# A change to a kernel

A Trainium2 kernel in raw Bass. Each change is traced through the code before it is run; then its result is given, and at the end why.

## The inputs

From the reference program:

~~~python
D_MODEL = 1024
BATCH = 1
SEQ = 1024
DEPTH = 1
CTX_LEN = 256
GRID_W = 64
D_MIX = D_MODEL
D_CONV = D_MIX // 2
D_RWKV = D_MIX - D_CONV
RWKV_HEAD = 64
RWKV_HEADS = D_RWKV // RWKV_HEAD
W_LORA = 64
A_LORA = 64
G_LORA = 128
N_DIR = 2
D_FF = ((8 * D_MODEL // 3 + 127) // 128) * 128
PROJ = 3 * D_CONV + 3 * D_RWKV + W_LORA + A_LORA + G_LORA
RMS_EPS = 1e-6
GN_EPS = 64e-5
DECAY_SCALE = math.exp(-0.5)
HEAD_DIM = 64
FOX_HEADS = 8
SB_HEADS = 4
POOL_GROUPS = 4
POOL_WINDOWS = (2, 4, 8, 16)
POOL_GROUP_DIM = 64
FOX_W = FOX_HEADS * HEAD_DIM
SB_W = SB_HEADS * HEAD_DIM
POOL_W = POOL_GROUPS * POOL_GROUP_DIM
D_MIX_2 = FOX_W + POOL_W + SB_W
Q_BLOCK = 128
EPS = 1e-6
NEG = -1e30
IN_SPLITS = (
    FOX_W, FOX_W, FOX_W, FOX_W,
    FOX_HEADS,
    POOL_W, POOL_W,
    SB_W, SB_W, SB_W, SB_W,
)
D_IN = sum(IN_SPLITS)
_drawn_inputs = setup_inputs
def setup_inputs(seed=0):
    out = dict(first_inputs(seed))
    for name, value in second_inputs(seed + 1).items():
        if name != "x":
            out[name + "_2"] = value
    return out
def setup_inputs(seed=0):
    import zlib
    import numpy as np
    out = dict(_drawn_inputs(seed))
    spreads = {}
    factors = {'ctx': 8.0,
     'c_ctx': 8.0,
     'ada_b': 3.484,
     'rw_w0': 2.736,
     'rw_w_up': 7.157,
     'rw_k_k': 8.0,
     'rw_k_a': 7.414,
     'rw_ln_g': 4.995,
     'rw_ln_b': 8.0,
     'ffn_conv_b': 8.0,
     'norm_g_2': 5.069,
     'q_norm_g_2': 8.0,
     'k_norm_g_2': 8.0,
     'pool_scale_2': 8.0}
    for name, (base, spread) in spreads.items():
        noise = np.random.default_rng([zlib.crc32(name.encode()), seed]).standard_normal(out[name].shape)
        drawn = base * np.exp(spread * noise) if base else spread * noise
        out[name] = __import__('jax').numpy.asarray(drawn.astype(out[name].dtype))
    for name, factor in factors.items():
        out[name] = (out[name] * factor).astype(out[name].dtype)
    return out
~~~

## The kernel

This version passes the check below. Parts that the changes do not touch are left out, as marked.

~~~python
import numpy as np
import concourse.bass as bass
import concourse.mybir as mybir
from contextlib import ExitStack
F32 = mybir.dt.float32
F32R = mybir.dt.float32r
BF16 = mybir.dt.bfloat16
ALU = mybir.AluOpType
ACT = mybir.ActivationFunctionType
P = 128
D = 1024
KD = D // P
SEQ, CTX = 1024, 256
# ... lines 14 to 17 left out
NFF = 22
GRID_W = 64
GRID_H = SEQ // GRID_W
C = 64
# ... lines 22 to 26 left out
BANK = 512
# ... lines 28 to 65 left out
def product(nc, out, w_hi, w_lo, x_hi, x_lo, nk, cols):
    for k in range(nk):
        for n, (w, x) in enumerate(((w_hi, x_hi), (w_hi, x_lo), (w_lo, x_hi))):
            last = nc.tensor.matmul(out, w[:, k, :], x[:, k, cols], start=(k == 0 and n == 0),
                                    stop=(k == nk - 1 and n == 2))
    return last
def projections(nc, d, t):
# ... lines 73 to 79 left out
    MODS, MOD_SLOTS = 32, 4
# ... lines 81 to 107 left out
    before = {name: old for name, old, _ in TILES}
# ... lines 109 to 116 left out
    with ExitStack() as st:
        sem = Sems(nc, st, "b_")
        sb = lambda n, s, dt=F32: st.enter_context(nc.sbuf_tensor("b_" + n, s, dt))
        raw = t["raw_in"]
        with nc.sbuf_tensor("b_ada_in", [P, SLOTS_ADA, NADA], F32) as ada_in:
# ... lines 122 to 126 left out
        gain = sb("gain", [P, 2, KD])
        acc = sb("acc", [P, MOD_SLOTS])
# ... lines 129 to 143 left out
        ps = [st.enter_context(nc.psum_tensor(f"b_ps{n}", [P, BANK], F32)) for n in range(8)]
# ... lines 145 to 150 left out
        h_hi, h_lo = t["h_hi"], t["h_lo"]
# ... lines 152 to 155 left out
        cols = lambda g: slice(GROUPS[g][0], GROUPS[g][0] + GROUPS[g][1])
# ... lines 157 to 170 left out
                sp.wait_ge(sem("made"), job(m, j))
# ... lines 172 to 210 left out
            sp.wait_ge(sem("h_lo"), 3)
# ... lines 212 to 258 left out
                                         pre[x][i][quarter(h, b), :, C // 2 * b:C // 2 * (b + 1)]).then_inc(sem("pb"), 16)
            store_job(m, 5)
            store_conv(m)
            sp.wait_ge(sem("pb"), 256)
# ... lines 263 to 296 left out
                    pe.wait_ge(sem("h_lo"), g + 1)
# ... lines 298 to 430 left out
                act.wait_ge(sem("raw"), 16 * (i + 1))
# ... lines 432 to 452 left out
                        act.wait_ge(sem("made"), job(m, 2 * g + 1))
# ... lines 454 to 475 left out
                    act.wait_ge(sem("made"), job(m, j - 2))
# ... lines 477 to 489 left out
                    act.wait_ge(sem("h_lo"), 3)
# ... lines 491 to 495 left out
                act.wait_ge(sem("gain"), 1)
# ... lines 497 to 501 left out
                a.then_inc(sem("h_hi"), 1)
# ... lines 503 to 616 left out
        def _(pool):
            TT, TS = nc.gpsimd.tensor_tensor, nc.gpsimd.tensor_scalar
# ... lines 619 to 635 left out
                pool.wait_ge(sem("h_hi"), g + 1)
# ... lines 637 to 674 left out
        def _(dve):
            TT, TS, STT = nc.vector.tensor_tensor, nc.vector.tensor_scalar, nc.vector.scalar_tensor_tensor
# ... lines 677 to 716 left out
                TT(ops[:, s, 3, 0:n], kd[:, s, 0:n], pinv[:, s, 0:n], ALU.mult).then_inc(sem("made"), 1)
# ... lines 718 to 720 left out
                    dve.wait_ge(sem("made"), job(n - 1, 2 * g + 1))
# ... lines 722 to 786 left out
                a.then_inc(sem("gain"), 1)
                dve.wait_ge(sem("gain"), 1)
# ... lines 789 to 796 left out
                dve.wait_ge(sem("h_hi"), g + 1)
                dve.wait_ge(sem("full"), g + 1)
                TT(h_lo[:, k0:KD, cols(g)], xin[:, k0:KD, cols(g)], h_hi[:, k0:KD, cols(g)].bitcast(F32),
                   ALU.subtract).then_inc(sem("h_lo"), 1)
# ... lines 801 to 816 left out
            dve.wait_ge(sem("h_hi"), 3)
# ... lines 818 to 883 left out
def scan(nc, d, t):
    DIRS, HEADS = range(2), range(2)
    ROWS = [slice(HEAD * h, HEAD * h + HEAD) for h in HEADS]
    BATCH = 4
# ... lines 888 to 890 left out
    with ExitStack() as st:
        sem = Sems(nc, st, "c_")
        sb = lambda n, s, dt=F32: st.enter_context(nc.sbuf_tensor("c_" + n, s, dt))
# ... lines 894 to 912 left out
        raw = ring("raw", [P, 2, PAIRS, C], 2)
# ... lines 914 to 949 left out
                done = sem(f"w1_raw{n}") if n < 3 else t["ahead"](f"w1_{n}")
# ... lines 951 to 975 left out
                sp.dma_start(nb[:, 0:HB * HB], d["pb"][T].rearrange("x h b n r c -> (x h b n) (r c)")).then_inc(sem("nb"), 16)
# ... lines 977 to 1037 left out
        def _(pe):
            def heads(out, *pairs):
                for q in range(PAIRS):
                    for n, (still, moving) in enumerate(pairs):
                        for rows in ROWS:
                            last = nc.tensor.matmul(out[rows, q], still[rows, q], moving[rows, q],
# ... lines 1044 to 1200 left out
        def _(dve):
            TT, TS, STT = nc.vector.tensor_tensor, nc.vector.tensor_scalar, nc.vector.scalar_tensor_tensor
# ... lines 1203 to 1205 left out
            def chain_y(x, s):
                wait("p_y", x, s + 1 - NCTX)
                wait("yo", 1 - x, 2 * MET - 1 - s - NCTX + 1)
                part = y[:, :, tokens(x, s)]
# ... lines 1210 to 1224 left out
            def tiles(buf, m, row, col):
                n, size = HB // (2 * m), 2 * m * (HB + 1)
                start = row * HB + col
                part = buf[:, 0:n * size].rearrange("p (b z) -> p b z", z=size)
# ... lines 1229 to 1237 left out
            def dots(out, left, right, negate):
# ... lines 1239 to 1242 left out
                for j in range(m):
                    last = TT(cube(term(j)), bc(left[:, :, :, j], 3, m), bc(right[:, :, j], 2, m), ALU.mult)
# ... lines 1245 to 1299 left out
            for s in range(STEPS):
# ... lines 1301 to 1308 left out
                T, part = (s + 6) // BATCH, (s + 6) % BATCH
# ... lines 1310 to 1312 left out
        def _(pool):
# ... lines 1314 to 1318 left out
            for k in range(KD // 2):
# ... lines 1320 to 1322 left out
                nc.gpsimd.tensor_tensor(hc[:, k, 1], hc[:, k, 1].bitcast(F32), hc[:, k, 0].bitcast(F32), ALU.subtract).then_inc(sem("hc_lo"), 1)
            for n in range(3):
# ... lines 1325 to 1327 left out
                nc.gpsimd.tensor_tensor(w1_lo[:, n], w1_raw[:, n % 2], w1_hi[:, n].bitcast(F32), ALU.subtract).then_inc(sem("w1_lo"), 1)
def mix_up(nc, d, t):
    G = range(2)
    CONV = KD // 2
    PLAIN = 2
    ROWS = GRID_H // 2
    cols = lambda g: slice(BANK * g, BANK * (g + 1))
    UP_FIRST = [(0, 0), (1, 0), (0, 1), (1, 1)]
    with ExitStack() as st:
        sem = Sems(nc, st, "e_")
        sb = lambda n, s, dt=F32: st.enter_context(nc.sbuf_tensor("e_" + n, s, dt))
        hc, h2, x1, y = t["hc"], t["h2"], t["x"], t["y"]
# ... lines 1340 to 1342 left out
        with ExitStack() as early:
            at_first = lambda n, s: early.enter_context(nc.sbuf_tensor("e_" + n, s, F32))[:]
# ... lines 1345 to 1347 left out
            g_up, sg = at_first("g_up", [P, CH]), at_first("sg", [P, SEQ])
        raw = sb("raw_up", [P, 2, KD, P])
        main_hi, main_lo = sb("main_hi", [P, 4, CONV, P], F32R), sb("main_lo", [P, 4, CONV, P], F32R)
# ... lines 1351 to 1357 stand in the diff
            whole = [whole0[:], t["whole1"]]
        t_lo_of = sb("t_lo0", [P, KD, BANK], F32R)[:], t["t_lo1"]
        gain = sb("gain", [P, KD])
        means, vars_, gates = (st.enter_context(nc.psum_tensor("e_" + n, [P, 2 * BANK], F32)) for n in ("means", "vars", "gates"))
# ... lines 1362 to 1365 left out
        acc = vars_[:].rearrange("p (h w) -> p h w", w=GRID_W)
        A11, S1, S2, S3, A12, S4, A22 = range(7)
        w_hi = {A11: main_hi[:, 0], S1: main_hi[:, 1], A12: main_hi[:, 2], A22: main_hi[:, 3], S3: late_hi[:, 0], S4: late_hi[:, 1], S2: t["s2_hi"]}
        w_lo = {A11: main_lo[:, 0], S1: main_lo[:, 1], A12: main_lo[:, 2], A22: main_lo[:, 3], S3: late_lo[:, 0], S4: late_lo[:, 1], S2: t["s2_lo"]}
        a_of = {A11: raw[:, 0, 0:CONV], A12: raw[:, 0, CONV:KD], S1: raw[:, 1, 0:CONV], A22: raw[:, 1, CONV:KD]}
        a21 = a_of[S1]
        sums_w = t["sums_w"]
        source = {**{n: a_of[n] for n in (A11, A12, A22)}, S1: sums_w[:, 0], S2: sums_w[:, 1], S3: sums_w[:, 2], S4: sums_w[:, 3]}
        FIRST = (A11, A12, S1, A22)
        made = lambda slot, i: i + 1 if slot in FIRST else i - PLAIN + 1
# ... lines 1376 to 1383 left out
        PRODUCTS = [(A11, b_of(top, 0)), (S1, (t_hi[T1], t_lo[T1])), (S2, (t_hi[T2], t_lo[T2])), (S3, (t_hi[T3], t_lo[T3])),
                    (A12, b_of(low, 0)), (S4, b_of(low, 1)), (A22, (t_hi[T4], t_lo[T4]))]
        READ_BY = ("p1c", "u4", "u2", "c22", "c11", "c12", "c21")
        P1, P5, P6, P7, P2, P3, P4 = range(7)
        made_by = {slot: n + 1 for n, (slot, _) in enumerate(PRODUCTS)}
        base = lambda i: 4 * PLAIN + 7 * (i - PLAIN)
# ... lines 1390 to 1395 stand in the diff
        bonus = [hi_lo.bitcast(F32) for hi_lo in (h2[:, CONV + j, 1] for j in range(PAIRS))]
        block = st.enter_context(nc.Block())
        @block.sync
        def _(sp):
            def load_x(n):
                sp.dma_start(x1[:, n], d["xT"][:, n]).then_inc(sem(f"x{n}"), 16)
# ... lines 1402 to 1427 left out
            sp.dma_start(raw[:], d["w_ffn"][0]).then_inc(sem("raw_first"), 16)
            for g in G:
                sp.wait_ge(sem("added"), 2 * KD + KD * (g + 1))
                sp.dma_start(d["x1s"][:, :, cols(g)], x1[:, :, cols(g)]).then_inc(sem("x_out"), 16)
            def load_up(i):
                sp.wait_ge(sem(f"w_lo{A22}"), i)
# ... lines 1434 to 1440 stand in the diff
                    load_up(i + 1)
                else:
                    sp.wait_ge(sem(f"w_lo{S4}"), made(S4, NFF - 1))
# ... lines 1444 to 1452 stand in the diff
                if j:
                    pe.wait_ge(sem("centred"), j)
# ... lines 1455 to 1464 left out
            def gating(j):
                if j == 0:
                    pe.wait_ge(sem("gate_in"), 32)
                else:
                    pe.wait_ge(sem("gated"), j)
# ... lines 1470 to 1472 left out
            def conv_part(n, g):
# ... lines 1474 to 1481 left out
                mm.then_inc(sem("part"), 1)
            def scan_part(g, n):
# ... lines 1484 to 1492 left out
                mm.then_inc(sem("part"), 1)
# ... lines 1494 to 1529 left out
            for n, (s, g) in enumerate(UP_FIRST):
                for slot in ((A11, A12), (S1, A22))[s]:
                    pe.wait_ge(sem(f"w_lo{slot}"), 1)
# ... lines 1533 to 1582 left out
        def _(act):
            A = nc.scalar.activation
            def w1_high(n):
                act.wait_ge(t["ahead"](f"w1_{n}") if n < 5 else sem(f"w1_raw{n}"), 16)
                act.wait_ge(sem("part"), 2 * (n - 3) + 2)
# ... lines 1588 to 1608 left out
                act.wait_ge(sem("gated"), j + 1)
# ... lines 1610 to 1664 left out
                    act.wait_ge(sem("raw"), 16 * i)
# ... lines 1666 to 1675 left out
            def grid_first(i, g):
# ... lines 1677 to 1679 left out
                A(rows_of(g), as_rows(first_ps[i][g]), ACT.Copy).then_inc(sem("grid_first"), 1)
            def val_first(i, g):
                act.wait_ge(sem("prod"), (2 + 2 * g, 4 + 3 + g)[i])
                A(val[g][i], first_ps[i][2 + g], ACT.Copy).then_inc(sem("val_first"), 1)
            def first_tap(i):
# ... lines 1685 to 1689 left out
                if i:
                    act.wait_ge(sem("silu"), i)
                A(acc, grid[:, 0:GRID_H, 0:GRID_W], ACT.Identity, scale=t["v_ffn_conv_w"][:, i:i + 1],
                  bias=t["v_ffn_conv_b"][:, i:i + 1]).then_inc(sem("first_tap"), 1)
            def first_kept(i):
# ... lines 1695 to 1697 left out
                A(p1c, bank_of(i, P1), ACT.Copy).then_inc(sem("p1c"), 1)
            def silu(i):
                act.wait_ge(sem("conv"), 8 * i + 8)
                if i:
                    act.wait_ge(sem("z"), i)
                A(act_g[:], vars_[:], ACT.Silu).then_inc(sem("silu"), 1)
# ... lines 1704 to 1725 left out
            act.wait_ge(sem("rim"), 1)
# ... lines 1727 to 1739 left out
            silu(0)
# ... lines 1741 to 1747 left out
            for slot in (S1, A12, S4, A22):
                up_high(slot, PLAIN)
            for i in range(PLAIN, NFF):
                first_kept(i)
                for slot in (A11, S1, S2) if i + 1 < NFF else ():
                    up_high(slot, i + 1)
                silu(i - 1)
                for slot in (S3, A12) if i + 1 < NFF else ():
                    up_high(slot, i + 1)
# ... lines 1757 to 1763 stand in the diff
            def w1_low(n):
                pool.wait_ge(sem("w1_hi"), n - 2)
                TT(w1_lo[:, n % 3], w1_raw[:, n % 2], w1_hi[:, n % 3].bitcast(F32), ALU.subtract).then_inc(sem("w1_lo"), 1)
            def w2_low(n):
                pool.wait_ge(sem("w2_hi"), n + 1)
                TT(w2_lo[:, n], w2_raw[:, n % 2], w2_hi[:, n].bitcast(F32), ALU.subtract).then_inc(sem("w2_lo"), 1)
            def mix_low(j):
                pool.wait_ge(sem("mix_hi"), j + 1)
                TT(lo[:, CONV + j], y[:, j], hi[:, CONV + j].bitcast(F32), ALU.subtract).then_inc(sem("mix_lo"), 1)
            def normed_low(g, k):
                pool.wait_ge(sem("n_hi"), KD * g + k + 1)
                TT(lo[:, k, cols(g)], whole[g][:, k], hi[:, k, cols(g)].bitcast(F32), ALU.subtract).then_inc(sem("n_lo1"), 1)
            def up_low(slot, i):
                pool.wait_ge(sem(f"w_hi{slot}"), made(slot, i))
                TT(w_lo[slot], a_of[slot] if i < PLAIN else source[slot], w_hi[slot].bitcast(F32), ALU.subtract).then_inc(sem(f"w_lo{slot}"), 1)
            def sum_w(slot, i):
                at = 4 * (i - PLAIN)
                if slot == S1:
                    pool.wait_ge(sem("raw"), 16 * i)
                    TT(sums_w[:, 0], a21, a_of[A22], ALU.add).then_inc(sem("sum_w"), 1)
                if slot == S2:
                    pool.wait_ge(sem("sum_w"), at + 1)
                    TT(sums_w[:, 1], sums_w[:, 0], a_of[A11], ALU.subtract).then_inc(sem("sum_w"), 1)
                if slot == S3:
                    TT(sums_w[:, 2], a_of[A11], a21, ALU.subtract).then_inc(sem("sum_w"), 1)
                if slot == S4:
                    pool.wait_ge(sem("sum_w"), at + 2)
                    TT(sums_w[:, 3], a_of[A12], sums_w[:, 1], ALU.subtract).then_inc(sem("sum_w"), 1)
            def t_low(n):
# ... lines 1793 to 1795 left out
                TT(t_lo[n], t_whole[n], t_hi[n].bitcast(F32), ALU.subtract).then_inc(sem(f"t_lo{n}"), 1)
# ... lines 1797 to 1812 left out
            pool.wait_ge(sem("part"), 2 * KD)
# ... lines 1814 to 1818 left out
            pool.wait_ge(sem("part"), 4 * KD)
# ... lines 1820 to 1842 left out
        def _(dve):
            TT, STT = nc.vector.tensor_tensor, nc.vector.scalar_tensor_tensor
# ... lines 1845 to 1854 left out
            def gated(j):
                dve.wait_ge(sem("bonus"), j + 1)
                dve.wait_ge(sem("p_gate"), j + 1)
                TT(y[:, j], y[:, j], gates[:], ALU.mult).then_inc(sem("gated"), 1)
            def added(q, n, g):
                dve.wait_ge(sem("part"), q + 1)
# ... lines 1861 to 1881 left out
            def normed_low(g, k):
                dve.wait_ge(sem("n_hi"), KD * g + k + 1)
                TT(lo[:, k, cols(g)], whole[g][:, k], hi[:, k, cols(g)].bitcast(F32), ALU.subtract).then_inc(sem("n_lo0"), 1)
# ... lines 1885 to 1887 left out
            def t_sum(n):
                if n == T1:
                    all_low(0)
                    dve.wait_ge(sem("shifted"), KD + CONV)
                    TT(t_whole[T1], whole[1][:, 0:CONV], whole[0][:, 0:CONV], ALU.subtract).then_inc(sem(f"t_whole{T1}"), 1)
                if n == T3:
                    all_low(1)
                    dve.wait_ge(sem(f"t_whole{T1}"), 1)
                    TT(t_whole[T3], whole[1][:, CONV:KD], whole[1][:, 0:CONV], ALU.subtract).then_inc(sem(f"t_whole{T3}"), 1)
                if n == T2:
                    dve.wait_ge(sem(f"t_whole{T3}"), 1)
                    TT(t_whole[T2], whole[1][:, CONV:KD], t_whole[T1], ALU.subtract).then_inc(sem(f"t_whole{T2}"), 1)
                if n == T4:
                    dve.wait_ge(sem(f"t_whole{T2}"), 1)
                    TT(t_whole[T4], whole[0][:, CONV:KD], t_whole[T2], ALU.subtract).then_inc(sem(f"t_whole{T4}"), 1)
            def t_low(n):
# ... lines 1904 to 1906 left out
                TT(t_lo[n], t_whole[n], t_hi[n].bitcast(F32), ALU.subtract).then_inc(sem(f"t_lo{n}"), 1)
            w_conv = t["v_ffn_conv_w"]
            def taps(i, part):
                for tap in part:
                    dy, dx = tap // 3, tap % 3
                    view = grid[:, dy:dy + GRID_H, dx:dx + GRID_W]
                    wt = w_conv[:, i + tap * NFF:i + tap * NFF + 1]
                    if tap > 1:
                        dve.wait_ge(sem("conv"), 8 * i + tap - 1)
                    else:
                        dve.wait_ge(sem("first_tap"), i + 1)
                    STT(out=acc, in0=view, scalar=wt, in1=acc, op0=ALU.mult, op1=ALU.add).then_inc(sem("conv"), 1)
            def sum_u2(i):
                dve.wait_ge(sem("prod"), base(i) + 1 + P6)
                dve.wait_ge(sem("p1c"), turn(i))
                if i > PLAIN:
                    dve.wait_ge(sem("u3"), turn(i) - 1)
                TT(u2, p1c, bank_of(i, P6), ALU.add).then_inc(sem("u2"), 1)
            def sum_u4(i):
                dve.wait_ge(sem("u2"), turn(i))
                if i > PLAIN:
                    dve.wait_ge(sem("c12"), turn(i) - 1)
                TT(u4, u2, bank_of(i, P5), ALU.add).then_inc(sem("u4"), 1)
# ... lines 1930 to 1939 stand in the diff
                TT(rows_of(0), as_rows(p1c), as_rows(bank_of(i, P2)), ALU.add).then_inc(sem("c11"), 1)
            def c12(i):
                dve.wait_ge(sem("prod"), base(i) + 1 + P3)
                dve.wait_ge(sem("conv"), 8 * i)
                TT(rows_of(1), as_rows(u4), as_rows(bank_of(i, P3)), ALU.add).then_inc(sem("c12"), 1)
# ... lines 1945 to 1951 stand in the diff
                    dve.wait_ge(sem("stored"), 16 * i)
                if i >= PLAIN:
                    dve.wait_ge(sem("c21"), turn(i))
                    dve.wait_ge(sem("c22"), turn(i))
# ... lines 1956 to 1962 stand in the diff
            add_conv(0, 0)
            add_conv(0, 1)
# ... lines 1965 to 1968 left out
            gated(0)
# ... lines 1970 to 1976 left out
            gated(1)
            add_conv(2, 1)
            add_conv(3, 0)
            gated(2)
# ... lines 1981 to 1984 left out
            gated(3)
            add_conv(4, 1)
            for n in range(5, KD):
# ... lines 1988 to 1994 stand in the diff
                fold(0, k)
                add_scan(*((0, k + 1) if k + 1 < KD else (1, 0)))
            dve.wait_ge(sem("gain"), 1)
# ... lines 1998 to 2001 left out
            for k in range(2, KD, 2):
                add_scan(1, 1 + k // 2)
                pre(0, k)
                normed_low(0, k - 2)
# ... lines 2006 to 2011 stand in the diff
                add_scan(1, k)
                fold(1, k)
# ... lines 2014 to 2020 left out
            taps(0, range(1, 9))
            t_low(T1)
            gated_up(0)
            t_low(T3)
            for i in range(PLAIN, NFF):
                taps(i - 1, range(1, 2))
                if i > PLAIN:
                    c21(i - 1)
                taps(i - 1, range(2, 6))
                sum_u2(i)
                taps(i - 1, range(6, 7))
                sum_u4(i)
                taps(i - 1, range(7, 8))
# ... lines 2034 to 2046 stand in the diff
    G0 = [(0, 0, 0), (0, 1, 0), (0, 0, 1), (0, 1, 1)] + [(0, j, b) for j in range(2, KD) for b in range(2)]
    UNITS = G0 + [(1, j, b) for _, j, b in G0]
    NU, NG = len(UNITS), len(G0)
    z_hi, z_lo, z_raw, raw = mem["z_hi"], mem["z_lo"], mem["z_raw"], t["raw_down"]
    stage, r1, r3 = mem["stage"], mem["r1"], mem["r3"]
    h_hi, h_lo, x, gain = mem["h_hi"], mem["h_lo"], t["x"], mem["gain"]
    first_hi, first_lo = ([h[0].rearrange("p k c -> p (k c)")[:, PART * P * i:PART * P * (i + 1)].rearrange("p (k c) -> p k c", c=P)
                           for i in range(2)] for h in (h_hi, h_lo))
    w_hi = [mem["w_hi"][:, i] for i in range(2)] + first_hi
    w_lo = [mem["w_lo"][:, i] for i in range(2)] + first_lo
# ... lines 2057 to 2059 left out
    bank_of = lambda g, j: ps[2] if (g, j) == (1, 1) else ps[(j + (g and j > 1)) % 2]
    ps, sums_ps = mem["ps"], mem["sums_ps"]
    cols = lambda g: slice(BANK * g, BANK * (g + 1))
    final_g = t["v_final_g"]
    squared, total = stage[0:2], stage[2:4]
    def load_w(sp, n):
        g, j, b = UNITS[n]
        sp.wait_ge(sem("w_lo0"), (n - 2) // 2 + 1) if n % 2 == 0 else sp.wait_ge(sem("w_lo1"), (n - 2) // 2 + 1)
        sp.dma_start(raw[:, n % 2], d["w_down"][j][:, PART * b:PART * (b + 1)]).then_inc(sem(f"w_raw{n % 2}"), 16)
    def load_z(sp, m):
        g, j = m // ZT, m % ZT
# ... lines 2071 to 2076 stand in the diff
        rows = slice(2 * n, 2 * n + 2)
        sp.dma_start(x[:, rows, cols(1)], d["x1s"][:, rows, cols(1)]).then_inc(sem("x_in1"), 16)
    def store_x3(sp, g):
# ... lines 2080 to 2096 stand in the diff
            load_w(sp, n)
            if 8 <= n < 12:
                load_x1(sp, n - 8)
        for m in range(2, 4):
            load_z(sp, ZT + m)
        load_w(sp, NG + 2)
        for m in range(4, 6):
            load_z(sp, ZT + m)
        load_w(sp, NG + 3)
        for m in range(6, ZT - 1):
            load_z(sp, ZT + m)
        load_w(sp, NG + 4)
        load_z(sp, 2 * ZT - 1)
# ... lines 2110 to 2123 left out
    def unit_there(pe, n):
        g, j, b = UNITS[n]
        pe.wait_ge(sem(f"w_lo{n % 2}"), n // 2 + 1)
# ... lines 2127 to 2130 left out
    def z_there(pe, g, f):
        pe.wait_ge(sem("z_lo"), g * ZT + f // 2 + 1)
# ... lines 2133 to 2139 left out
    def tensor(pe):
        for g in range(HALVES):
# ... lines 2142 to 2148 left out
            for n in range(NG * g + 4, NG * g + NG):
                unit_there(pe, n)
                for k in range(PART):
                    unit(pe, n, k)
                if n == NG + 6:
# ... lines 2154 to 2160 stand in the diff
            else:
                act.wait_ge(sem("unit"), NG)
        nc.scalar.activation(z_hi[:, 2 * j:2 * j + 2], z_raw[:, m % 2], ACT.Copy).then_inc(sem("z_hi"), 1)
    def split_w(act, n):
        if n < 2:
            act.wait_ge(t["ahead"](f"down{n}"), 16)
        else:
            act.wait_ge(sem(f"w_raw{n % 2}"), 16 * (n // 2))
        if w_before(n) is not None:
            act.wait_ge(sem("unit"), w_before(n) + 1)
        nc.scalar.activation(w_hi[w_slot(n)], raw[:, n % 2], ACT.Copy).then_inc(sem("w_hi"), 1)
    def squares(act, g, k):
        act.wait_ge(sem("added"), g * KD + k + 1)
        if k == 0:
            act.wait_ge(sem("z_lo"), 2 * ZT)
            if g:
                act.wait_ge(sem("h_lo"), KD)
# ... lines 2178 to 2182 left out
    def root(act, g, a):
        r = (r1, r3)[a]
# ... lines 2185 to 2192 left out
        act.wait_ge(sem(f"ln{a}"), g + 1)
        nc.scalar.activation(r, r, ACT.Exp, scale=-0.5).then_inc(sem(("r1", "r3")[a]), 1)
    def high(act, g, k):
# ... lines 2196 to 2209 stand in the diff
        split_w(act, NG)
        for m in range(3):
            split_z(act, ZT + m)
        split_w(act, NG + 1)
        for m in range(3, 5):
            split_z(act, ZT + m)
        split_w(act, NG + 2)
        for m in range(5, 7):
            split_z(act, ZT + m)
        split_w(act, NG + 3)
        for m in range(7, ZT - 1):
            split_z(act, ZT + m)
        split_w(act, NG + 4)
        split_z(act, 2 * ZT - 1)
        split_w(act, NG + 5)
# ... lines 2225 to 2246 left out
        for n in range(NG + 14, NU):
            split_w(act, n)
# ... lines 2249 to 2255 left out
    def gpsimd(pool):
        for n in range(NU):
            if n != 1:
                pool.wait_ge(sem("w_hi"), n + 1)
                nc.gpsimd.tensor_tensor(w_lo[w_slot(n)], raw[:, n % 2], w_hi[w_slot(n)].bitcast(F32),
                                        ALU.subtract).then_inc(sem(f"w_lo{n % 2}"), 1)
    TT, STT = nc.vector.tensor_tensor, nc.vector.scalar_tensor_tensor
    def low_z(dve, m):
        j = m % ZT
        dve.wait_ge(sem("z_hi"), m + 1)
        TT(z_lo[:, 2 * j:2 * j + 2], z_raw[:, m % 2], z_hi[:, 2 * j:2 * j + 2].bitcast(F32), ALU.subtract).then_inc(sem("z_lo"), 1)
    def add(dve, g, j):
        dve.wait_ge(sem("unit"), UNITS.index((g, j, 1)) + 1)
        if j == 0:
            dve.wait_ge(sem(f"x_in{g}"), (16, 64)[g])
        xs = x[:, j, cols(g)]
        STT(out=xs, in0=bank_of(g, j), scalar=t["mod"][:, 0, 40 + j:41 + j], in1=xs, op0=ALU.mult, op1=ALU.add).then_inc(sem("added"), 1)
# ... lines 2273 to 2279 left out
    def mean(dve, g):
        dve.wait_ge(sem("r1"), g + 1)
        TT(r3, r1, r1, ALU.mult).then_inc(sem("m"), 1)
        dve.wait_ge(sem("m"), 2 * g + 1)
        TT(r3, r3, sums_ps[1], ALU.mult).then_inc(sem("m"), 1)
    def both_roots(dve, g):
        dve.wait_ge(sem("r3"), g + 1)
        TT(r3, r3, r1, ALU.mult).then_inc(sem("rr"), 1)
        dve.wait_ge(sem("rr"), g + 1)
    def low_there(eng, g, k):
        if g and k % 2:
            eng.wait_ge(sem("h_lo_pool"), k // 2 + 1)
        else:
            eng.wait_ge(sem("h_lo"), KD + k // 2 + 1 if g else k + 1)
    def normed(dve, g, k):
        if k >= 4:
            low_there(dve, g, k - 4)
        STT(out=stage[k % 4], in0=x[:, k, cols(g)], scalar=gain[:, k:k + 1], in1=r3, op0=ALU.mult, op1=ALU.mult).then_inc(sem("h"), 1)
    def low(dve, g, k):
        dve.wait_ge(sem("h_hi"), g * KD + k + 1)
        TT(h_lo[g][:, k], stage[k % 4], h_hi[g][:, k].bitcast(F32), ALU.subtract).then_inc(sem("h_lo"), 1)
    def gpsimd_tail(pool):
        for k in range(1, KD, 2):
            pool.wait_ge(sem("h_hi"), KD + k + 1)
            nc.gpsimd.tensor_tensor(h_lo[1][:, k], stage[k % 4], h_hi[1][:, k].bitcast(F32), ALU.subtract).then_inc(sem("h_lo_pool"), 1)
    def x3(dve, g, k):
        STT(out=x[:, k, cols(g)], in0=x[:, k, cols(g)], scalar=final_g[:, k:k + 1], in1=r1, op0=ALU.mult, op1=ALU.mult).then_inc(sem("x3"), 1)
    def norm_out(dve, g):
# ... lines 2308 to 2313 left out
            if k + 3 < KD:
                normed(dve, g, k + 3)
        for k in range(KD):
# ... lines 2317 to 2326 stand in the diff
            low_z(dve, m)
        add(dve, 0, KD - 1)
        for m in range(ZT + 7, 2 * ZT):
            low_z(dve, m)
        dve.wait_ge(sem("gain"), 1)
# ... lines 2332 to 2354 left out
def attention(nc, d, t):
# ... lines 2356 to 2379 left out
    cols = lambda g: slice(BANK * g, BANK * (g + 1))
# ... lines 2381 to 2390 left out
    with ExitStack() as st:
        sem = Sems(nc, st, "g_")
        sb = lambda n, s, dt=F32: st.enter_context(nc.sbuf_tensor("g_" + n, s, dt))
# ... lines 2394 to 2407 stand in the diff
            z_lo, down_hi, down_lo = at_first("z_lo", [P, NFF, BANK]), at_first("down_hi", [P, 2, NFF // 2, P]), at_first("down_lo", [P, 2, NFF // 2, P])
        q, k = ([sb(f"{n}{i}", [P, SEQ]) for i in range(2)] for n in "qk")
        vt = [sb(f"vt{i}", [P, QT, P]) for i in range(2)]
# ... lines 2411 to 2423 left out
        ps = [st.enter_context(nc.psum_tensor(f"g_ps{n}", [P, BANK], F32)) for n in range(2)]
        pb = [st.enter_context(nc.psum_tensor(f"g_pb{n}", [P, 2 * BANK], F32)) for n in range(3)]
        ahead_bank = [ps[1][:], pb[0][:, 0:BANK], pb[0][:, BANK:2 * BANK], ps[0][:]]
        turned = [pb[2][:, 0:BANK], pb[2][:, BANK:2 * BANK]]
        piece = lambda n: negc[:, n // 2, BANK * (n % 2):BANK * (n % 2 + 1)]
        h_hi, h_lo, ident = [h0_hi[:], h1_hi[:]], [h0_lo[:], h1_lo[:]], t["c_ident"]
# ... lines 2430 to 2435 stand in the diff
        acc_part = lambda j, g: acc[j][:, cols(g)] if j >= 3 else x[:, 2 * j + g, BANK:SEQ]
        out_at = lambda p: out[:, p // 4, P * (p % 4):P * (p % 4 + 1)]
        halves = lambda ap: ap.rearrange("p (g c) -> p g c", g=2)
        final_bank = [pb[b][:, cols(g)] for b in range(2) for g in range(2)]
# ... lines 2440 to 2442 left out
        def _(sp):
            def load(w):
                sp.wait_ge(sem("lo"), w - 1)
                sp.dma_start(raw[:, w % 2], d["w2"][w]).then_inc(sem(f"raw{w % 2}"), 16)
            def store(o):
                sp.wait_ge(sem("out_hi"), o + 1)
                sp.dma_start(d["mix2"][0, :, MIX[o]], out_hi.bitcast(F32)).then_inc(sem("stored"), 16)
                sp.wait_ge(sem("out_lo"), o + 1)
                sp.dma_start(d["mix2"][1, :, MIX[o]], out_lo.bitcast(F32)).then_inc(sem("stored"), 16)
# ... lines 2452 to 2455 left out
            def load_x3(j):
                if j < 3:
                    sp.dma_start(x[:, 2 * j:2 * j + 2, BANK:SEQ], halves(d["x3s"][:, j])).then_inc(sem(f"x3_{j}"), 16)
                else:
                    sp.dma_start(acc[j], d["x3s"][:, j]).then_inc(sem(f"x3_{j}"), 16)
# ... lines 2461 to 2466 left out
            for w in range(2):
                sp.wait_ge(down["sem"](f"w_lo{w}"), down["units"] // 2)
                sp.dma_start(raw[:, w], d["w2"][w]).then_inc(t["ahead"](f"w2_{w}"), 16)
# ... lines 2470 to 2489 left out
            for n in range(LAST):
# ... lines 2491 to 2494 left out
                if n == LAST - 1:
# ... lines 2496 to 2498 left out
                    sp.wait_ge(sem("stored"), 32 * (2 + n))
# ... lines 2500 to 2502 left out
            sp.wait_ge(sem("stored"), 32 * (2 + LAST))
            load_mixed(1 + LAST, sem("mixed_last"))
            load(OUT0 + 3)
            sp.wait_ge(sem("silu"), 2 + 2 * TURNS)
# ... lines 2507 to 2523 left out
                    pe.wait_ge(sem("read"), c - 3 if c <= NAHEAD else c)
# ... lines 2525 to 2545 left out
                pe.wait_ge(sem("read"), chunk[(f"v{m}", g)] + 1)
# ... lines 2547 to 2563 left out
                    pe.wait_ge(sem("read"), chunk[(f"k{n}", p // 4)] + 1)
# ... lines 2565 to 2594 left out
                    pe.wait_ge(sem("gated"), i)
# ... lines 2596 to 2610 left out
                    pe.wait_ge(sem("read"), len(CHUNKS))
# ... lines 2612 to 2620 left out
                mm.then_inc(sem("part"), 1)
# ... lines 2622 to 2653 left out
            pe.wait_ge(sem("read"), NAHEAD)
# ... lines 2655 to 2691 left out
                        act.wait_ge(sem("part"), 2 * (w - 2 - OUT0) + 2)
# ... lines 2693 to 2700 left out
                A(sq[:, 0, cols(g)], src, ACT.Copy).then_inc(sem("read"), 1)
# ... lines 2702 to 2710 left out
                      ).then_inc(sem("read"), 1)
                else:
                    act.wait_ge(sem("silu"), 2 + 2 * m)
                    if m >= 2:
                        act.wait_ge(sem("gated"), QT * (m - 1))
# ... lines 2716 to 2721 left out
                    A(vt[m % 2][:, 4 * g:4 * g + 4].rearrange("p b c -> p (b c)"), there(f"t{m}", g), ACT.Copy).then_inc(sem("read"), 1)
# ... lines 2723 to 2726 left out
                        act.wait_ge(sem("read"), chunk[(("sq", "sk")[x] + str(m), 1)] + 1)
# ... lines 2728 to 2741 left out
                    act.wait_ge(sem("stored"), 32 * o)
                A(halves(out_hi), out, ACT.Copy).then_inc(sem("out_hi"), 1)
            def split_m3(g):
                act.wait_ge(sem("gated"), LAST * QT + 4 * (g + 1))
# ... lines 2746 to 2753 left out
            act.wait_ge(down["sem"]("x3_stored"), 16)
# ... lines 2755 to 2762 left out
                A(px[:, j, cols(g)], there(PX[j], g), ACT.Copy).then_inc(sem("read"), 1)
            read_ff(0)
            read_px(0, 0)
            act.wait_ge(down["sem"]("w_lo1"), down["units"] // 2)
# ... lines 2767 to 2772 left out
            act.wait_ge(sem("read"), 3)
# ... lines 2774 to 2782 left out
                    act.wait_ge(sem("silu"), 1)
# ... lines 2784 to 2823 left out
            pool.wait_ge(down["sem"]("w_lo0"), down["units"] // 2)
# ... lines 2825 to 2828 left out
                    pool.wait_ge(sem("stored"), 32 * o)
# ... lines 2830 to 2857 left out
        def _(dve):
            TT, TS, STT = nc.vector.tensor_tensor, nc.vector.tensor_scalar, nc.vector.scalar_tensor_tensor
# ... lines 2860 to 2862 left out
                dve.wait_ge(sem("read"), chunk[(FF, 1)] + 1)
# ... lines 2864 to 2871 left out
                dve.wait_ge(sem("read"), chunk[(PX[j], 1)] + 1)
# ... lines 2873 to 2884 left out
            def silu(n, g, dst):
                dve.wait_ge(sem("read"), chunk[(n, g)] + 1)
                return STT(out=dst[:, cols(g)], in0=dst[:, cols(g)], scalar=1.0, in1=sq[:, 0, cols(g)], op0=ALU.add, op1=ALU.mult)
            def pool_out(j):
                dve.wait_ge(sem("silu"), j + 1)
# ... lines 2890 to 2893 left out
                    dve.wait_ge(down["sem"]("x3_stored"), 32)
# ... lines 2895 to 2899 left out
                dve.wait_ge(sem("read"), chunk[(f"{AT[p][0]}{m}", g)] + 1)
                dve.wait_ge(sem("silu"), 2 + 2 * m)
# ... lines 2902 to 2918 left out
                    a.then_inc(sem("silu"), 1)
# ... lines 2920 to 2950 left out
                dve.wait_ge(sem("part"), c + 1)
# ... lines 2952 to 2961 left out
            def gated(i):
                n, p = i // QT, i % QT
                qs = slice(P * p, P * (p + 1))
                dve.wait_ge(sem("silu"), 2 + 2 * n + 2)
# ... lines 2966 to 2975 left out
                a.then_inc(sem("gated"), 1)
                if p == QT - 1:
                    dve.wait_ge(sem("gated"), i + 1)
# ... lines 2979 to 2991 left out
                a.then_inc(sem("silu"), 1)
# ... lines 2993 to 3031 left out
def program(nc):
# ... lines 3033 to 3035 left out
    with ExitStack() as whole:
        ahead = Sems(nc, whole, "ahead_")
        keep = lambda st, n, s, dt=F32, **k: st.enter_context(nc.sbuf_tensor(n, s, dt, **k))[:]
# ... lines 3039 to 3048 left out
        with ExitStack() as mixer:
# ... lines 3050 to 3054 left out
            with ExitStack() as st:
                t["raw_in"] = keep(st, "raw_in", [P, KD, P])
                t["c_row"] = keep(st, "c_row", [P, D])
                with nc.sbuf_tensor("h_spare", [P, 2, KD, TOK], F32) as spare:
                    t["h_spare"] = spare[:]
                t["h_hi"], t["h_lo"] = keep(st, "h_hi", [P, KD, TOK], F32R), keep(st, "h_lo", [P, KD, TOK], F32R)
                projections(nc, d, t)
            scan(nc, d, t)
        with ExitStack() as rest:
            with nc.sbuf_tensor("x", [P, KD, SEQ], F32, side="right") as x:
                t["x"] = x[:]
            t["w_2"] = keep(rest, "w_2", [P, KD, SEQ], F32R, side="right")
            with ExitStack() as st:
                t["h2"] = keep(st, "h2", [P, KD, 2, SEQ], F32R)
                t["h2_hi"], t["h2_lo"] = (t["h2"][:, :, a] for a in range(2))
                with ExitStack() as w_out:
                    t["w2_raw"] = keep(w_out, "w_out_raw", [P, 2, KD // 2, P], side="right")
# ... lines 3072 to 3078 stand in the diff
                    t["combine"] = keep(up, "combine", [P, 7, BANK], side="right")
                t["raw_down"] = keep(rest, "raw_down", [P, 2, NFF // 2, P], side="right")
                mix_up(nc, d, t)
            attention(nc, d, t)
def constants():
    row, col = np.arange(P)[:, None], np.arange(P)[None, :]
    s, u = (np.arange(P) % C)[:, None], np.arange(C)[None, :]
    tri = lambda keep: keep.astype(np.float32)
    parts = {"ident": np.eye(P), "ones": np.ones((P, P)), "headones": tri(row // HEAD == col // HEAD),
             "negcausal": -1e30 * tri(col > row), "negstrict": -1e30 * tri(col >= row)}
    before = [s < u, s > u]
# ... lines 3090 to 3146 left out
~~~

## The check

Each version is built for the chip and then run in the instruction-level simulator with its race detector on. The run must end, and the outputs must be finite and agree with the reference within bounds. A version can fail by a data race, a semaphore race, a deadlock, NaN or inf, wrong values, a read of memory that it has not written, or a refusal by the build. The simulator fills memory that was never written with NaN and refuses most reads of bytes that still belong to an earlier tile.

## Change 1, to the kernel above

~~~diff
--- before.py
+++ after.py
@@ -1351,7 +1351,7 @@
         with ExitStack() as norming:
             squared, total = (norming.enter_context(nc.sbuf_tensor("e_" + n, [P, 2, BANK], F32))[:] for n in ("squared", "total"))
         late_hi, late_lo = sb("late_hi", [P, 2, CONV, P], F32R), sb("late_lo", [P, 2, CONV, P], F32R)
-        grid = sb("grid", [P, GRID_H + 2, GRID_W + 2])
+        grid = t["grid"]
         act_g = sb("act_g", [P, SEQ])
         z = sb("z", [P, SEQ])
         with nc.sbuf_tensor("e_whole0", [P, KD, BANK], F32) as whole0:
@@ -1390,6 +1390,7 @@
         bank_of = lambda i, n: banks[(7 * (i - PLAIN) + n) % NB]
         p1c, u2, u4 = (t["combine"][:, n] for n in range(3))
         val = [[t["combine"][:, 3 + 2 * g + n] for n in range(2)] for g in G]
+        val_of = lambda g, i: x1[:, g, BANK:SEQ] if i == NFF - 1 else val[g][i % 2]
         rows_of = lambda g: grid[:, 1 + ROWS * g:1 + ROWS * (g + 1), 1:1 + GRID_W]
         as_rows = lambda ap: ap.rearrange("p (h w) -> p h w", w=GRID_W)
         shift = t["mod"][:, 0, 24:32]
@@ -1434,7 +1435,7 @@
                 sp.dma_start(raw[:], d["w_ffn"][i]).then_inc(sem("raw"), 16)
             def store(i):
                 sp.wait_ge(sem("z"), i + 1)
-                sp.dma_start(d["zs"][i], z[:]).then_inc(sem("stored"), 16)
+                sp.dma_start(d["zs"][i], z[:]).then_inc(sem("stored") if i < NFF - 2 else t["ahead"]("z_stored"), 16)
             load_up(1)
             for i in range(1, NFF):
                 if i + 1 < NFF:
@@ -1444,9 +1445,13 @@
                     sp.wait_ge(sem("prod"), base(NFF - 1) + made_by[S2])
                     for s in range(2):
                         sp.dma_start(t["raw_down"][:, s], d["w_down"][s][:, 0:NFF // 2]).then_inc(t["ahead"](f"down{s}"), 16)
+                    sp.wait_ge(sem(f"w_lo{A22}"), made(A22, NFF - 1))
+                    sp.wait_ge(sem("stored"), 16 * 4)
+                    for m in range(2):
+                        sp.dma_start(raw[:, m].rearrange("p k c -> p (k c)").rearrange("p (n c) -> p n c", c=BANK),
+                                     d["zs"][2 * m:2 * m + 2, :, cols(0)].rearrange("n p c -> p n c")).then_inc(t["ahead"](f"z{m}"), 16)
                 store(i - 1)
-            store(NFF - 1)
-            sp.wait_ge(sem("stored"), 16 * NFF)
+            sp.wait_ge(sem("stored"), 16 * (NFF - 2))
         @block.tensor
         def _(pe):
             def mean(j):
@@ -1757,7 +1762,6 @@
                 first_tap(i)
                 for slot in (S4, A22) if i + 1 < NFF else ():
                     up_high(slot, i + 1)
-            silu(NFF - 1)
         @block.gpsimd
         def _(pool):
             TT = nc.gpsimd.tensor_tensor
@@ -1930,10 +1934,10 @@
             def sum_u3(i):
                 dve.wait_ge(sem("prod"), base(i) + 1 + P7)
                 dve.wait_ge(sem("z"), i - 1)
-                TT(val[0][i % 2], u2, bank_of(i, P7), ALU.add).then_inc(sem("u3"), 1)
+                TT(val_of(0, i), u2, bank_of(i, P7), ALU.add).then_inc(sem("u3"), 1)
             def c22(i):
                 dve.wait_ge(sem("u4"), turn(i))
-                TT(val[1][i % 2], u4, bank_of(i, P7), ALU.add).then_inc(sem("c22"), 1)
+                TT(val_of(1, i), u4, bank_of(i, P7), ALU.add).then_inc(sem("c22"), 1)
             def c11(i):
                 dve.wait_ge(sem("prod"), base(i) + 1 + P2)
                 dve.wait_ge(sem("conv"), 8 * i)
@@ -1945,7 +1949,7 @@
             def c21(i):
                 dve.wait_ge(sem("prod"), base(i) + 1 + P4)
                 dve.wait_ge(sem("u3"), turn(i))
-                TT(val[0][i % 2], val[0][i % 2], bank_of(i, P4), ALU.add).then_inc(sem("c21"), 1)
+                TT(val_of(0, i), val_of(0, i), bank_of(i, P4), ALU.add).then_inc(sem("c21"), 1)
             def gated_up(i):
                 dve.wait_ge(sem("silu"), i + 1)
                 if i:
@@ -1956,7 +1960,7 @@
                 else:
                     dve.wait_ge(sem("val_first"), 2 * i + 2)
                 for g in G:
-                    a = TT(z[:, cols(g)], act_g[:, cols(g)], val[g][i % 2], ALU.mult)
+                    a = TT(z[:, cols(g)], act_g[:, cols(g)], val_of(g, i), ALU.mult)
                 a.then_inc(sem("z"), 1)
             centred(0)
             centred(1)
@@ -1988,7 +1992,6 @@
                 for g in G:
                     add_conv(n, g)
             STT(out=gain[:], in0=t["mod"][:, 0, 32:40], scalar=1.0, in1=t["v_norm2_g"], op0=ALU.add, op1=ALU.mult).then_inc(sem("gain"), 1)
-            nc.vector.memset(grid[:], 0.0).then_inc(sem("rim"), 1)
             add_scan(0, 0)
             add_scan(0, 1)
             for k in range(1, KD):
@@ -2006,6 +2009,7 @@
                 pre(0, k + 1)
                 fold(1, 1 + k // 2)
             add_scan(1, 5)
+            nc.vector.memset(grid, 0.0).then_inc(sem("rim"), 1)
             normed_low(0, KD - 2)
             fold(1, 5)
             for k in range(6, KD):
@@ -2034,13 +2038,13 @@
                 sum_u3(i)
                 taps(i - 1, range(8, 9))
                 c22(i)
+                if i == NFF - 1:
+                    gated_up(i - 1)
                 c11(i)
                 c12(i)
-                gated_up(i - 1)
-            taps(NFF - 1, range(1, 2))
+                if i < NFF - 1:
+                    gated_up(i - 1)
             c21(NFF - 1)
-            taps(NFF - 1, range(2, 9))
-            gated_up(NFF - 1)
 def ffn_down(nc, d, t, sem, mem):
     HALVES, ZT = 2, NFF // 2
     PART = NFF // 2
@@ -2071,6 +2075,25 @@
         if m >= 2:
             sp.wait_ge(sem("z_lo"), m - 1)
         sp.dma_start(z_raw[:, m % 2], d["zs"][2 * j:2 * j + 2, :, cols(g)].rearrange("n p c -> p n c")).then_inc(sem(f"z_raw{m % 2}"), 16)
+    grid, acc, act_g, last = t["grid"], mem["acc"], mem["gated"], NFF - 1
+    def taps_late(dve, part):
+        for tap in part:
+            if tap > 1:
+                dve.wait_ge(sem("conv_late"), tap - 1)
+            STT(out=acc, in0=grid[:, tap // 3:tap // 3 + GRID_H, tap % 3:tap % 3 + GRID_W],
+                scalar=t["v_ffn_conv_w"][:, last + tap * NFF:last + tap * NFF + 1], in1=acc, op0=ALU.mult, op1=ALU.add).then_inc(sem("conv_late"), 1)
+    def silu_late(act):
+        act.wait_ge(sem("conv_late"), 8)
+        nc.scalar.activation(act_g.rearrange("p (h w) -> p h w", w=GRID_W), acc, ACT.Silu).then_inc(sem("silu_late"), 1)
+    def gated_late(dve):
+        dve.wait_ge(sem("silu_late"), 1)
+        by_half = act_g.rearrange("p (g c) -> p g c", c=BANK)
+        TT(by_half, by_half, x[:, 0:2, BANK:SEQ], ALU.mult).then_inc(sem("z_late"), 1)
+    def store_late(sp):
+        sp.wait_ge(sem("z_late"), 1)
+        sp.dma_start(d["zs"][last], act_g).then_inc(sem("z_stored"), 16)
+        sp.wait_ge(sem("z_stored"), 16)
+        sp.wait_ge(t["ahead"]("z_stored"), 16)
     def load_x(sp, g):
         sp.dma_start(x[:, :, cols(g)], d["x1s"][:, :, cols(g)]).then_inc(sem(f"x_in{g}"), 16)
     def load_x1(sp, n):
@@ -2080,17 +2103,18 @@
         sp.wait_ge(sem("x3"), KD * (g + 1))
         sp.dma_start(d["x3s"][:, :, cols(g)], x[:, :, cols(g)]).then_inc(sem("x3_stored"), 16)
     def sync(sp):
-        for m in range(2):
-            load_z(sp, m)
+        load_z(sp, 2)
+        load_z(sp, 3)
         load_x(sp, 0)
         load_w(sp, 2)
         load_w(sp, 3)
-        for m in range(2, 8):
+        for m in range(4, 8):
             load_z(sp, m)
         load_w(sp, 4)
         for m in range(8, 10):
             load_z(sp, m)
         load_w(sp, 5)
+        store_late(sp)
         for m in range(10, ZT + 2):
             load_z(sp, m)
         for n in range(6, NG + 2):
@@ -2154,7 +2178,10 @@
                     square_sums(pe, 0)
     def split_z(act, m):
         g, j = m // ZT, m % ZT
-        act.wait_ge(sem(f"z_raw{m % 2}"), 16 * (m // 2 + 1))
+        if m < 2:
+            act.wait_ge(t["ahead"](f"z{m}"), 16)
+        else:
+            act.wait_ge(sem(f"z_raw{m % 2}"), 16 * (m // 2))
         if g:
             if j < ZT - 1:
                 act.wait_ge(sem("z_free"), 2 * j + 2 if 2 * j + 1 < PART else 2 * j + 1)
@@ -2196,14 +2223,18 @@
         act.wait_ge(sem("h"), g * KD + k + 1)
         nc.scalar.activation(h_hi[g][:, k], stage[k % 4], ACT.Copy).then_inc(sem("h_hi"), 1)
     def scalar(act):
-        for n in range(2):
-            split_w(act, n)
-        for m in range(4):
+        split_w(act, 0)
+        split_z(act, 0)
+        split_w(act, 1)
+        for m in range(1, 4):
             split_z(act, m)
         split_w(act, 2)
         split_z(act, 4)
         split_w(act, 3)
-        for m in range(5, ZT):
+        for m in range(5, 9):
+            split_z(act, m)
+        silu_late(act)
+        for m in range(9, ZT):
             split_z(act, m)
         for n in range(4, NG):
             split_w(act, n)
@@ -2317,10 +2348,18 @@
             x3(dve, g, k)
     def vector(dve):
         TT(gain, final_g, t["v_norm_g_2"], ALU.mult).then_inc(sem("gain"), 1)
+        taps_late(dve, range(1, 3))
+        low_z(dve, 0)
         dve.wait_ge(sem("w_hi"), 2)
         TT(w_lo[1], raw[:, 1], w_hi[1].bitcast(F32), ALU.subtract).then_inc(sem("w_lo1"), 1)
-        for m in range(ZT):
+        for m in range(1, 7):
             low_z(dve, m)
+            taps_late(dve, range(m + 2, m + 3))
+        low_z(dve, 7)
+        low_z(dve, 8)
+        gated_late(dve)
+        low_z(dve, 9)
+        low_z(dve, 10)
         for j in range(KD - 1):
             add(dve, 0, j)
         for m in range(ZT, ZT + 7):
@@ -2394,14 +2433,15 @@
         x, raw_down = t["x"], t["raw_down"]
         raw = raw_down[:, :, 0:KD]
         w_hi, w_lo = ([t["w_2"][:, :, 2 * P * i + P * a:2 * P * i + P * (a + 1)] for i in range(2)] for a in range(2))
-        h0_hi, h0_lo = sb("h0_hi", [P, KD, BANK], F32R), sb("h0_lo", [P, KD, BANK], F32R)
         with nc.sbuf_tensor("g_z_hi", [P, NFF, BANK], F32R) as z_hi:
             z_hi = z_hi[:]
         h1_hi, h1_lo = sb("h1_hi", [P, KD, BANK], F32R), sb("h1_lo", [P, KD, BANK], F32R)
         out_hi, out_lo = sb("out_hi", [P, SEQ], F32R)[:], sb("out_lo", [P, SEQ], F32R)[:]
         gs0 = sb("gs0", [P, SEQ])
+        h0_hi = sb("h0_hi", [P, KD, BANK], F32R)
+        v = sb("v", [P, SEQ])
         negc = sb("negc", [P, 2, SEQ])
-        v = sb("v", [P, SEQ])
+        h0_lo = sb("h0_lo", [P, KD, BANK], F32R)
         gain = sb("gain", [P, KD])
         with ExitStack() as early:
             at_first = lambda n, s: early.enter_context(nc.sbuf_tensor("g_" + n, s, F32R))[:]
@@ -2430,6 +2470,7 @@
         down = ffn_down(nc, d, t, Sems(nc, st, "f_"), {
             "z_hi": z_hi, "z_lo": z_lo, "z_raw": negc[:].rearrange("p s (n c) -> p s n c", c=BANK), "w_hi": down_hi, "w_lo": down_lo,
             "stage": [piece(n) for n in range(4)], "r1": v[:, 0:BANK], "r3": v[:, BANK:SEQ], "h_hi": h_hi, "h_lo": h_lo, "gain": gain[:],
+            "acc": pb[0][:].rearrange("p (h w) -> p h w", w=GRID_W), "gated": v[:],
             "ps": [pb[1][:, cols(g)] for g in range(2)] + [ps[0][:]], "sums_ps": turned})
         m_hi, m_lo = h_hi, h_lo
         acc = [None] * 3 + [sq[:, 0], sq[:, 1], rstd[:, 0], rstd[:, 1], v[:]]
@@ -3072,7 +3113,10 @@
                     t["w2_hi"], t["w2_lo"] = (keep(w_out, n, [P, KD, KD // 2, P], F32R, side="right") for n in ("w_out_hi", "w_out_lo"))
                 with ExitStack() as up:
                     t["sums_w"] = keep(up, "sums_w", [P, 4, KD // 2, P], side="right")
-                    t["s2_hi"], t["s2_lo"] = (keep(up, n, [P, KD // 2, P], F32R, side="right") for n in ("s2_hi", "s2_lo"))
+                    t["s2_hi"] = keep(up, "s2_hi", [P, KD // 2, P], F32R, side="right")
+                    keep(up, "beside_grid", [P, 2 * P], side="right")
+                    t["grid"] = keep(up, "grid", [P, GRID_H + 2, GRID_W + 2], side="right")
+                    t["s2_lo"] = keep(up, "s2_lo", [P, KD // 2, P], F32R, side="right")
                     with nc.sbuf_tensor("whole1", [P, KD, BANK], F32, side="right") as whole1:
                         t["whole1"] = whole1[:]
                     t["t_lo1"] = keep(up, "t_lo1", [P, KD, BANK], F32R, side="right")
~~~

### Trace

1. The diff, in order.
- mix_up: `grid` moves from a left tensor to `t["grid"]`. `val_of` sends channel block 21's values to `x1[:, g, BANK:SEQ]`.
- `store(20)` signals ahead `z_stored`. Two DMAs bring zs[0:4], first half, into `raw`. `store(21)` goes, and the closing wait becomes 16*20.
- `silu(21)`, taps 1 to 8 of block 21 and `gated_up(21)` leave mix_up. The memset of `grid` moves after `add_scan(1, 5)`, and `gated_up(20)` moves before `c11(21)`.
- ffn_down: adds `taps_late`, `silu_late`, `gated_late` and `store_late`, and new orders on sync, scalar and vector. `split_z` 0 and 1 wait on ahead semaphores.
- attention: reorders `h0_hi`, `v`, `negc`, `h0_lo`; `acc` is `pb[0]` and `gated` is `v`.
- program: adds `beside_grid` and `grid` between `s2_hi` and `s2_lo` on the right.

2. Right side, in offsets below `x` (32 KiB). `sums_w` takes 0-8K, `s2_hi` 8-10K, the pad 10-11K, `grid` (18*66*4 = 4752 bytes) 11K to about 15.64K. `raw_down` is 2*11*128*4 = 11K and takes 0-11K once `up` has closed. `grid` therefore survives the down loads. Growth of the mix_up total is only the 1K pad, since `grid` left the other side. The base total cannot be formed.

3. Does the moved memset hit live output weights? `w_out_hi` lies at offsets 4-20K and, allocated from the right, its row k is at 18-2k to 20-2k. `grid` touches rows 2, 3 and 4. The memset follows `add_scan(1, 5)`, whose `part` count is in a left-out line. If rows are output blocks, as `add_scan(1, k)` suggests, those rows have been consumed. The placement fits that need.

4. Left side, base B. `h2` is 8*2*1024*4 = 64K. The visible tensors then give `raw` 64-72K, `main_hi` 72-80K, `main_lo` 80-88K, `late_hi` 88-92K, `late_lo` 92-96K, `act_g` 96-100K, `z` 100-104K, `t_lo0` 104-120K. Lines 1340 to 1342 are left out; a tensor there would shift this.
In attention `h1_hi`, `h1_lo`, `out_hi`, `out_lo`, `gs0` take 0-44K, over `z_hi`; `h0_hi` 44-60K, `v` 60-64K, `negc` 64-72K, `h0_lo` 72-88K, `gain` 32 bytes, and then `z_lo` from 88K+32, 44K long. `negc` lands exactly on `raw`, which the new preload needs. That agreement supports the table.

5. Preload of z. `sp.wait_ge(sem("stored"), 16 * 4)` comes after stores 0 to 19 have been issued. Could later stores fill the count? `gated_up(i)` waits `stored` 16*i before rewriting `z`, so one counted store is in flight at a time. The count 64 means stores 0 to 3. The `w_lo{A22}` wait is the one `load_up` uses before rewriting `raw`. The data is read later under the name `g_negc` though written under `e_raw_up`; likewise `acc` was written as `e_vars` and is read as `g_pb0`. PSUM order means, vars, gates against ps0, ps1, pb0 puts both on banks 2 and 3 if allocation is in order. Whether the simulator treats such a renamed read as another tile's bytes is not settled by the code; it stays a risk.

6. Late arithmetic. `taps_late(1, 2)`, then m = 1..6 giving taps 3..8, makes eight increments, and `silu_late` waits for 8. Each tap above 1 waits for the previous count. Tap 1 has no wait on `first_tap(21)`; the end of mix_up's Block separates them, and its contents are not printed. `grid` is last written by `c11(21)` and `c12(21)` on DVE. `x[:, 0:2, BANK:SEQ]` is written by `c22(21)` and `c21(21)`, and `load_x(0)` covers only columns 0-511. The first `load_x1` comes after `store_late`. Those reads hold their values.

7. Semaphore counts. `load_z(2)` is the first user of `z_raw0`, and `split_z(2)` waits 16*(2//2) = 16. For m = 10 the wait is 80, five loads (2, 4, 6, 8, 10). Deadlock? `store_late` needs `gated_late`, which needs `low_z(8)`; loads up to 9 precede `store_late`, so the inputs are there. `split_z(8)` precedes `silu_late`. No cycle in the printed lines.

8. Who waits for `store(20)`? It issues `sp.dma_start(d["zs"][i], z[:])` with ahead `z_stored`. The closing wait of mix_up is now `16 * (NFF - 2)`, stores 0 to 19 only. The sole printed wait on ahead `z_stored` is in `store_late`. Until then this DMA may still be reading `e_z`, 100-104K.

9. Are those bytes rewritten before that wait? `low_z(m)` writes `z_lo[:, 2*j:2*j+2]`, 4 KiB at 88K+32+4K*m. For m = 2 it is 96K+32 to 100K+32, touching the first 32 bytes of `z`. For m = 3 it is 100K+32 to 104K+32, nearly all of `z`. `vector` runs both in `for m in range(1, 7)`, before `gated_late`. `store_late` waits for `z_late`, which comes after them, so its wait cannot protect them.

10. Is there an indirect order? `low_z(3)` waits `z_hi` 4, so `split_z(3)`, so the semaphore of `load_z(3)`. `load_z(3)` is issued on SP after `store(20)`, but the Trainium skill's DMA page says completion is not FIFO per issuing engine, and only the full count on a DMA's own semaphore shows that it is done. `load_z(3)` waits `z_lo` 2, a DVE count, not `z_stored`. `load_x(0)` and `load_w` wait on nothing of the store. The end of a Block can stop the engines, yet the ahead DMAs are designed to cross it, and the removed wait for all NFF stores was what had covered the store of the last `z`. No printed wait closes this.

11. DRAM and `v`. `store_late` waits for both zs[21] and zs[20] before `load_z(10)`, which reads them. `v` as `gated` is at 60-64K, apart from `z_hi`, and its `r1`/`r3` use follows `add`, later than the store's wait. Both hold.

12. Weighing. Counts, late taps and `grid` placement close. The strongest fault is the in-flight read of `z` by `store(20)` against DVE writes of `z_lo` at m = 2 and 3, unordered on every schedule given the layout in step 4. The renamed reads come earlier in time but rest on unseen simulator behaviour. The forecast is a data race. Left-out allocations and how the detector orders DMAs on one queue are the doubt.

Verdict before the run: it fails with a data race (chance of passing: 36 in 100).

### Result

The version read memory that it had not written, or went out of bounds.

~~~text
RuntimeError: Attempt to read data for psum tensor g_pb0 (id: 24) accessed memory that's potentially conflicting with
  - e_vars (line 1361, 
~~~

## Trying a fix

Step 5 found this: `g_pb0`, mem's `acc`, is read over `e_vars` from line 1361; the message is cut there. The late taps need the `e_vars` handle, and the `raw` preload its own. Steps 8 to 10's open `z` store needs a DVE wait.

~~~diff
--- before.py
+++ after.py
@@ -1365,4 +1365,6 @@
         NB = len(banks)
         acc = vars_[:].rearrange("p (h w) -> p h w", w=GRID_W)
+        t["acc_late"] = acc
+        t["z_first"] = [raw[:, m].rearrange("p k c -> p (k c)").rearrange("p (n c) -> p n c", c=BANK) for m in range(2)]
         A11, S1, S2, S3, A12, S4, A22 = range(7)
         w_hi = {A11: main_hi[:, 0], S1: main_hi[:, 1], A12: main_hi[:, 2], A22: main_hi[:, 3], S3: late_hi[:, 0], S4: late_hi[:, 1], S2: t["s2_hi"]}
@@ -1449,5 +1451,5 @@
                     sp.wait_ge(sem("stored"), 16 * 4)
                     for m in range(2):
-                        sp.dma_start(raw[:, m].rearrange("p k c -> p (k c)").rearrange("p (n c) -> p n c", c=BANK),
+                        sp.dma_start(t["z_first"][m],
                                      d["zs"][2 * m:2 * m + 2, :, cols(0)].rearrange("n p c -> p n c")).then_inc(t["ahead"](f"z{m}"), 16)
                 store(i - 1)
@@ -2071,4 +2073,5 @@
         sp.wait_ge(sem("w_lo0"), (n - 2) // 2 + 1) if n % 2 == 0 else sp.wait_ge(sem("w_lo1"), (n - 2) // 2 + 1)
         sp.dma_start(raw[:, n % 2], d["w_down"][j][:, PART * b:PART * (b + 1)]).then_inc(sem(f"w_raw{n % 2}"), 16)
+    z_of = lambda m: t["z_first"][m] if m < 2 else z_raw[:, m % 2]
     def load_z(sp, m):
         g, j = m // ZT, m % ZT
@@ -2188,5 +2191,5 @@
             else:
                 act.wait_ge(sem("unit"), NG)
-        nc.scalar.activation(z_hi[:, 2 * j:2 * j + 2], z_raw[:, m % 2], ACT.Copy).then_inc(sem("z_hi"), 1)
+        nc.scalar.activation(z_hi[:, 2 * j:2 * j + 2], z_of(m), ACT.Copy).then_inc(sem("z_hi"), 1)
     def split_w(act, n):
         if n < 2:
@@ -2295,5 +2298,7 @@
         j = m % ZT
         dve.wait_ge(sem("z_hi"), m + 1)
-        TT(z_lo[:, 2 * j:2 * j + 2], z_raw[:, m % 2], z_hi[:, 2 * j:2 * j + 2].bitcast(F32), ALU.subtract).then_inc(sem("z_lo"), 1)
+        if m == 2:
+            dve.wait_ge(t["ahead"]("z_stored"), 16)
+        TT(z_lo[:, 2 * j:2 * j + 2], z_of(m), z_hi[:, 2 * j:2 * j + 2].bitcast(F32), ALU.subtract).then_inc(sem("z_lo"), 1)
     def add(dve, g, j):
         dve.wait_ge(sem("unit"), UNITS.index((g, j, 1)) + 1)
@@ -2471,5 +2476,5 @@
             "z_hi": z_hi, "z_lo": z_lo, "z_raw": negc[:].rearrange("p s (n c) -> p s n c", c=BANK), "w_hi": down_hi, "w_lo": down_lo,
             "stage": [piece(n) for n in range(4)], "r1": v[:, 0:BANK], "r3": v[:, BANK:SEQ], "h_hi": h_hi, "h_lo": h_lo, "gain": gain[:],
-            "acc": pb[0][:].rearrange("p (h w) -> p h w", w=GRID_W), "gated": v[:],
+            "acc": t["acc_late"], "gated": v[:],
             "ps": [pb[1][:, cols(g)] for g in range(2)] + [ps[0][:]], "sums_ps": turned})
         m_hi, m_lo = h_hi, h_lo
~~~

The accumulator and the first two z pieces are now read under the names that wrote them, as `t["x"]` already is after its context closes. The wait before `low_z(2)` covers the last open store of `z` and adds no cycle, since that store was issued in mix_up's Block. No space or count changes. The remaining risks are a left-out allocation over `grid` or `raw`, and an unprinted wait. The balance favours a pass. Chance of passing: 76 in 100.

The patched version passed the check.

The run confirms the patch as a whole: the reads through `t["acc_late"]` and `t["z_first"]` are accepted. If the addresses coincide, as they likely do, these hunks move the same bytes as before, so they only quiet the check; no chip run was made. "Steps 8 to 10's open `z` store needs a DVE wait" is false: `low_z(2)` was already ordered. The printed message names only `g_pb0` over `e_vars`, so no run shows by itself that the read of the `raw` preload through `negc` was refused.

## Why change 1 failed

The rule comes from the stated check: most reads of bytes that still belong to an earlier tile are refused. Before the change, `first_tap`, the taps and `silu` of block 21 all used `vars_` inside mix_up, and z pieces 0 and 1 were loaded and read through `negc`.

The rule on the `z` store is another. Within one ring, a later packet's write comes after an earlier packet's read. `store(20)` only reads `z`, and `load_z(2)` follows it on SP. Both have 128 partitions outermost, so both use 16 engines. `low_z(2)` waits for `z_hi` 3, hence for the full count of `load_z(2)`, and by then the read of `z` is over.

PSUM data belongs to physical banks. If allocation is in order, `pb[0]` takes the banks of `vars_`, and a chip would likely have read the same sum without the repair.

The trace in hindsight. Step 5 reached the cause, then called its treatment unsettled. The check's own text says that most such reads are refused, and `"acc": pb[0][:]` with no writer before `in1=acc` was printed. Step 12 ranked it below a race.

That race does not exist. Step 10 used the DMA page's rule about completion order and missed the order of an earlier read before a later write within one ring. `load_z(2)` and `load_z(3)` follow `store(20)` on SP, and `low_z(2)` and `low_z(3)` wait for them through `z_hi`. "Unordered on every schedule" was false, and so were step 8's claim that the store may still be reading `z` until the wait in `store_late` and step 10's "No printed wait closes this". The patched version inherits the mistake as an extra wait, so its pass does not by itself test this order; the argument rests on the code.

To carry over. When a change carries data from one phase into another at a fixed address, check that the later read uses the tensor through which the bytes were written; equal addresses do not satisfy this checker. For a DMA that only reads a buffer, check also whether a later DMA on the same rings has completed before the buffer is overwritten.
